# A change to a kernel

A Trainium2 kernel in raw Bass. Each change is traced through the code before it is run; then its result is given, and at the end why.

## The inputs

From the reference program:

~~~python
D_MODEL = 1024
BATCH = 1
SEQ = 512
DEPTH = 2
N_ATTN_HEADS = 4
QK_NOPE_DIM = 128
QK_ROPE_DIM = 64
QK_HEAD_DIM = QK_NOPE_DIM + QK_ROPE_DIM
V_HEAD_DIM = 128
Q_RANK = 256
KV_RANK = 128
ATTN_WIDTH = N_ATTN_HEADS * V_HEAD_DIM
ROPE_THETA = 10000.0
Q_BLOCK = 128
CONV_CH = 512
CONV_WIDTH = 31
CONV_PAD = CONV_WIDTH // 2
D_MIX = ATTN_WIDTH + CONV_CH
IN_WIDTH = Q_RANK + KV_RANK + QK_ROPE_DIM + 2 * CONV_CH
N_EXPERTS = 16
CAPACITY_FACTOR = 2
EXPERT_FF = 1024
N_MOD = 6
EPS = 1e-6
DEPTH_2 = 1
N_MEM = 256
CHUNK = 128
A_GROUPS = 8
A_WIDTH = 1024
A_GROUP_DIM = A_WIDTH // A_GROUPS
B_HEADS = 10
B_WIDTH = 1280
B_HEAD_DIM = B_WIDTH // B_HEADS
CONV_WIDTH_2 = 4
LRU_C = 8.0
C_HEADS = 4
C_HEAD_DIM = 256
C_WIDTH = C_HEADS * C_HEAD_DIM
N_BRANCH = 3
IN_WIDTH_2 = 2 * A_WIDTH + 2 * B_WIDTH + C_WIDTH + N_BRANCH * D_MODEL
SPLIT_POINTS = (A_WIDTH, 2 * A_WIDTH, 2 * A_WIDTH + B_WIDTH, 2 * A_WIDTH + 2 * B_WIDTH,
                2 * A_WIDTH + 2 * B_WIDTH + C_WIDTH)
def setup_inputs(seed=0):
    out = dict(first_inputs(seed))
    for name, value in second_inputs(seed + 1).items():
        if name != "x":
            out[name + "_2"] = value
    return out
def setup_inputs(seed=0):
    import zlib
    import numpy as np
    out = dict(_drawn_inputs(seed))
    spreads = {}
    factors = {'q_latent_g': 8.0,
     'kv_latent_g': 3.834,
     'q_head_g': 7.658,
     'k_head_g': 7.41,
     'conv_b': 5.205,
     'conv_norm_b': 8.0}
    for name, (base, spread) in spreads.items():
        noise = np.random.default_rng([zlib.crc32(name.encode()), seed]).standard_normal(out[name].shape)
        drawn = base * np.exp(spread * noise) if base else spread * noise
        out[name] = __import__('jax').numpy.asarray(drawn.astype(out[name].dtype))
    for name, factor in factors.items():
        out[name] = (out[name] * factor).astype(out[name].dtype)
    return out
~~~

## The kernel

This version passes the check below. Parts that the changes do not touch are left out, as marked.

~~~python
import math
from contextlib import ExitStack
import concourse.bass as bass
from concourse import mybir
F32 = mybir.dt.float32
I32 = mybir.dt.int32
ALU = mybir.AluOpType
ACT = mybir.ActivationFunctionType
AX_X = mybir.AxisListType.X
P = 128
D = 1024
KT = D // P
S = 512
TT = S // P
DEPTH = 2
N_MOD = 6
# ... lines 17 to 19 left out
CONV_CH, TAPS = 512, 31
CT = CONV_CH // P
PAD = TAPS // 2
YW = S + 2 * PAD
EXPERTS, CAP = 16, 64
# ... lines 25 to 33 stand in the diff
TABLES = 5 * TT * D + 2 * HEADS * QK + HEADS * (NOPE + VD)
# ... lines 35 to 40 left out
N1G, N2G, ADA, QLG, KVG, CB, CNG, CNB, QHG, KHG, QRG, KRG, NVEC = 0, 8, 16, 64, 66, 67, 71, 75, 79, 80, 81, 82, 83
SHIFT1, SCALE1, GATE1, SHIFT2, SCALE2, GATE2 = (m * KT for m in range(N_MOD))
C_IDENT, C_ROT, C_SLOT, C_PAIR, C_FREQ, C_PSLOT, C_EPS6, C_EPS5, C_ALL = 0, 128, 256, 384, 432, 433, 434, 435, 436
C_L1G, C_L1B, C_MG, C_MB = (C_ROT + i * 8 for i in range(4))
GROUP = 32
FR = mybir.dt.float32r
class Steps:
    def __init__(self, engine, semaphore):
        self.engine, self.semaphore, self.count = engine, semaphore, 0
    def __call__(self, instruction):
        self.count += 1
        instruction.then_inc(self.semaphore, 1)
    def settle(self):
        self.engine.wait_ge(self.semaphore, self.count)
# ... lines 55 to 62 left out
def input_columns():
    first = Q_RANK + KV_RANK + ROPE
    return [c0 + c * P for c in range(CT) for c0 in (first + CONV_CH, first)] + [0, P, Q_RANK, Q_RANK + KV_RANK]
def input_weights(region, i):
    if i < 2 * CT:
        at = (i + 8) % 12 * KT * P
        return region[:, at:at + KT * P].rearrange("p (k n) -> p k n", k=KT)
    first = Q_RANK + KV_RANK + ROPE
    rest = region[:, TT * D:TT * D + KT * first].rearrange("p (k n) -> p k n", k=KT)
    c0 = input_columns()[i]
# ... lines 73 to 79 stand in the diff
def ada_landed(c, n):
    place = ADA_PLACES[c]
    return 16 * ADA_PLACES.count(place) * n + 16 * (ADA_PLACES[:c].count(place) + 1)
def vector_rows(M):
    return (M["hy"][:, 6 * S + i * P:6 * S + (i + 1) * P] for i in range(2))
def load_rows(sp, A, M, n, ahead):
    rowsA, rowsB = vector_rows(M)
    def at(name):
        return A[name][bass.ds(n, 1)]
    row = 0
    for name, count in (("norm1_g", KT), ("norm2_g", KT), ("b_ada", N_MOD * KT), ("q_latent_g", 2), ("kv_latent_g", 1),
                        ("conv_b", CT), ("conv_norm_g", CT), ("conv_norm_b", CT)):
        sp.dma_start(rowsA[row:row + count, :], at(name).rearrange("a (k p) -> (a k) p", p=P)).then_inc(ahead["rows"], 16)
        row += count
    sp.dma_start(rowsA[QHG:QHG + 1, :], at("q_head_g")[:, 0:NOPE]).then_inc(ahead["rows"], 16)
    sp.dma_start(rowsA[KHG:KHG + 1, :], at("k_head_g")[:, 0:NOPE]).then_inc(ahead["rows"], 16)
    for r, name in ((QRG, "q_head_g"), (KRG, "k_head_g")):
        sp.dma_start(rowsA[r:r + 1, :].rearrange("p (a n) -> p a n", a=2),
                     at(name)[:, NOPE:QK].unsqueeze(1).to_broadcast([1, 2, ROPE])).then_inc(ahead["rows"], 16)
    sp.dma_start(rowsB[0:TAPS * CT, :], at("conv_w").rearrange("a t (c p) -> (a t c) p", p=P)).then_inc(ahead["rows"], 16)
def load_ada(sp, A, M, n, c, ahead):
    w_ada = A["w_ada"][bass.ds(n, 1)].rearrange("a (k p) n -> p (a k) n", p=P)
    sp.dma_start(first_rows(M, c), w_ada[:, 2 * c:2 * c + 2, 0:4 * HALF]).then_inc(ahead["ada"][c], 16)
# ... lines 103 to 132 left out
def prologue(nc, A, sem, M):
    ahead = dict(tables=sem("tables_out"), rows=sem("ahead_rows"), ada=[sem(f"ada_in{i}") for i in range(4)],
                 slot_in=[sem(f"slot_in{i}") for i in range(SLOTS)], rows_in2=sem("rows_in2"), rows2=M["scr"][:, 3, 0:2 * P], chunk=[first_mixer_chunk(M, i) for i in range(SLOTS)], mem=tuple(memory_halves(M)), halves=first_halves(M))
    ps, const, xT = M["ps"], M["const"], M["xT"]
    ident = const[:, C_IDENT:C_IDENT + P]
    x_tok, scr = M["ring"][:, 0:TT * D].rearrange("p (t d) -> p t d", t=TT), M["scr"]
    c_rows, ones = M["one_hot_T"][:, 0:P], M["ones"]
# ... lines 140 to 144 left out
    x_turned, c_turned, x_kept, c_act, ones_set = (
        sem(n) for n in ("x_turned", "c_turned", "x_kept", "c_act", "ones_set"))
    angle_ready, p_step, p_act, p_sq = sem("angle_ready"), sem("p_step"), sem("p_act"), sem("p_sq")
    sq = M["hy"][:, KT * S:2 * KT * S].rearrange("p (k n) -> p k n", k=KT)
    with nc.Block() as block:
# ... lines 150 to 192 left out
        def _(dve):
# ... lines 194 to 214 left out
            dve.tensor_scalar(cos, turns, -1.0, PI / 2, ALU.mult, ALU.add).then_inc(angle_ready, 1)
# ... lines 216 to 222 left out
def layer(nc, A, sem, M, l, ahead):
    ps, const, xT, ring, scr = M["ps"], M["const"], M["xT"], M["ring"], M["scr"]
# ... lines 225 to 227 left out
    ones = M["ones"]
    pair = const[:, C_PAIR:C_PAIR + 3 * GROUP // 2]
    cos, sin = ring[:, TABLES:TABLES + S], ring[:, TABLES + S:TABLES + 2 * S]
    hy, h_tok, one_hot_T = M["hy"], M["h_tok"], M["one_hot_T"]
# ... lines 232 to 234 left out
    rin = hy[:, KT * S:2 * KT * S].rearrange("p (k n) -> p k n", k=2 * HEADS)
# ... lines 236 to 241 stand in the diff
    w_in_high = [M["one_hot_T_r"][:, i * KT * P:(i + 1) * KT * P].rearrange("p (k n) -> p k n", k=KT) for i in range(3)]
# ... lines 243 to 247 left out
    w_in, w_in_low = ([input_weights(M[n], i) for i in range(IN_TILES)] for n in ("ring", "ring_r"))
    w_out = ring[:, 3 * CHUNK:5 * CHUNK].rearrange("p (k n) -> p k n", k=KT)
# ... lines 250 to 263 left out
    w_r = h_tok[:, CT * YW:CT * YW + KT * GROUP].rearrange("p (k n) -> p k n", k=KT)
# ... lines 265 to 292 left out
    x_e, sg, hid = (scr[:, 0, :], hy[:, 7 * S:8 * S]), scr[:, 1, :], scr[:, 2, :]
# ... lines 294 to 299 left out
    h_high3 = M["one_hot_T_r"][:, 0:CHUNK].rearrange("p (t d) -> p t d", t=TT)
# ... lines 301 to 308 stand in the diff
    pad_zero, proj, act_proj, dve_proj = (sem(n) for n in ("pad_zero", "proj", "act_proj", "dve_proj"))
    lat_sq, lat_ss, lat_root, lat_inv, lat_bc, lat_ready = (sem(n) for n in ("lat_sq", "lat_ss", "lat_root", "lat_inv", "lat_bc", "lat_ready"))
    qk_mm, qk_ev, rot_mm, roped, head_ss, head_root, head_cols, kd_ready, kb_mm, qk_ready = (
        sem(n) for n in ("qk_mm", "qk_ev", "rot_mm", "roped", "head_ss", "head_root", "head_cols", "kd_ready", "kb_mm", "qk_ready"))
    s_done, nm_ready, exp_done, inv_ready, prob_ready, t_done, pt_ev, pv_done, pv_ev = (
        sem(n) for n in ("s_done", "nm_ready", "exp_done", "inv_ready", "prob_ready", "t_done", "pt_ev", "pv_done", "pv_ev"))
    conv_tap, cmean, cdev, csq, cvar, croot, cinv, cbc, cnorm, cmix = (
        sem(n) for n in ("conv_tap", "cmean", "cdev", "csq", "cvar", "croot", "cinv", "cbc", "cnorm", "cmix"))
    wout_done, x1_ready = sem("wout_done"), sem("x1_ready")
    r_mm, rT_kept, r_done, r_sub, r_exp, aff_ready, affT_done, htok_mm, htok_ev, htok_low, rank_ready, rankT_done = (
        sem(n) for n in ("r_mm", "rT_kept", "r_done", "r_sub", "r_exp", "aff_ready", "affT_done", "htok_mm", "htok_ev", "htok_low", "rank_ready", "rankT_done"))
# ... lines 320 to 323 left out
        sem(n) for n in ("chunk_used", "s_built", "xe_mm", "xe_ready", "st_mm", "st_free", "sg_ready", "hid_ready", "hidT_mm", "hidT_ready", "ye_free"))
    ye_hi_ready, ye_lo_ready, out_done, x2_ready = (sem(n) for n in ("ye_hi_ready", "ye_lo_ready", "out_done", "x2_ready"))
    d_step, t_sq = sem("d_step"), sem("t_sq")
    mem_in, mem_step, mem_var, mem_root, mem_norm, mem_mm, mem_vec, memT_ready, memT_split, kv_split = (
        sem(n) for n in ("mem_in", "mem_step", "mem_var", "mem_root", "mem_norm", "mem_mm", "mem_vec", "memT_ready", "memT_split", "kv_split"))
# ... lines 329 to 336 left out
    def at(name):
        return A[name][bass.ds(l, 1)]
    with nc.Block() as block:
        @block.sync
        def _(sp):
            w_ada = at("w_ada").rearrange("a (k p) n -> p (a k) n", p=P)
# ... lines 343 to 353 stand in the diff
                else:
                    sp.wait_ge(ahead["tables"], 16)
# ... lines 356 to 369 stand in the diff
                w = w.rearrange("a e (h p k) n -> h p (a e k) n", h=2, k=4)
# ... lines 371 to 375 left out
            sp.wait_ge(cmix, CT)
# ... lines 377 to 409 left out
        def _(pool):
# ... lines 411 to 413 left out
            pool.wait_ge(ada_used, 4)
# ... lines 415 to 420 stand in the diff
                pool.tensor_tensor(h_low3[:, i // 2, cs], h_tok3[:, i // 2, cs], h_high3[:, i // 2, cs].bitcast(F32), ALU.subtract).then_inc(htok_low, 1)
# ... lines 422 to 428 left out
        def _(pe):
# ... lines 430 to 438 left out
            def sum_and_route(kt):
                pe.wait_ge(n_sq, kt + 1)
                grouped_sum(0, 0, scr[:, kt % 4, :], kt == 0, kt == KT - 1).then_inc(n_ss, 1)
# ... lines 442 to 444 left out
                for g in range(TT):
                    mm = pe.matmul(ps[GROUP * g:GROUP * (g + 1), 1, 0:P], w_rs[:, kt, :], xT[:, kt, g * P:(g + 1) * P], start=(kt == 0), stop=(kt == KT - 1))
                mm.then_inc(r_mm, 1)
# ... lines 448 to 460 stand in the diff
                for k in range(2):
                    kt = 2 * c + k
                    for n in range(4):
                        for g in range(4):
                            at_column = HALF * n + P * g
                            mm = pe.matmul(ps[GROUP * g:GROUP * (g + 1), n, 0:P], c_rep[:, kt, :], piece[:, k, at_column:at_column + P],
# ... lines 467 to 473 stand in the diff
            pe.wait_ge(n_inv, 1)
# ... lines 475 to 478 left out
            for c in range(4):
                ada_turn(c, 4)
            pe.wait_ge(vec_ready, 2)
            for at_tile, i in enumerate(IN_ORDER):
# ... lines 483 to 497 left out
                if at_tile >= 2:
                    pe.wait_ge(w_in_ready, at_tile + 1)
                    w_high = w_in_high[at_tile % 3]
                    w_low = w_in_low[i if i < IN_TILES - 1 else 2 * CT]
                    for kt in range(KT):
                        pe.matmul(ps[:, bank, :], w_high[:, kt, :], h_high[:, kt, :], start=(kt == 0), stop=False)
# ... lines 504 to 525 stand in the diff
            def rotate(i, bank):
                pe.matmul(ps[:, bank, :], rot, krg[:] if i == 0 else qr[:, i - 1, :], start=True, stop=True).then_inc(rot_mm, 1)
            def token_vectors(i):
                for n, vector in enumerate((smod[:, KT:2 * KT], mod[:, SHIFT2:SHIFT2 + KT])):
                    out = ps[GROUP * i:GROUP * (i + 1), 7, GROUP + KT * n:GROUP + KT * (n + 1)].rearrange("p (h k) -> p k h", h=2)
                    for k in range(4):
                        pe.matmul(out[:, k, :], every_fourth[:, k, :], vector.rearrange("p (h g) -> p g h", h=2)[:, i, :], start=True, stop=True)
            def router_bias(kts):
# ... lines 534 to 542 stand in the diff
                if i == 5:
                    pe.wait_ge(dve_proj, CT)
# ... lines 545 to 557 left out
                else:
# ... lines 559 to 569 stand in the diff
                        small.then_inc(r_bias_mm, 1)
# ... lines 571 to 624 left out
            for i in range(4 * HEADS + 3):
# ... lines 626 to 648 left out
                if i >= 6 and i % TT == 2:
# ... lines 650 to 652 left out
                        pe.wait_ge(pv_ev, h)
# ... lines 654 to 670 stand in the diff
                for n, kt in enumerate(MIX_ORDER):
# ... lines 672 to 799 left out
            def turn_memory(kt):
                bank, col = MEM_AT[kt]
# ... lines 802 to 827 left out
                    grouped_sum(SQ_SUM, 0, x_sq[:, dt, :], dt == 0, dt == KT - 1)
# ... lines 829 to 839 stand in the diff
                    act.wait_ge(w_in_in[i // 2], 32 if i < 2 * CT else 16)
                if at_tile >= 3:
                    act.wait_ge(proj, at_tile - 2)
                if i < IN_TILES - 1:
                    act.activation(high, w_in[i], ACT.Copy).then_inc(w_in_split, 1)
                else:
                    act.activation(high.rearrange("p k (a n) -> p k a n", a=2),
# ... lines 847 to 852 stand in the diff
                act.activation(hT[:, kt, :], hT[:, kt, :], ACT.Identity, bias=mod[:, SHIFT1 + kt:SHIFT1 + kt + 1],
                               scale=smod[:, kt:kt + 1]).then_inc(h_ready, 1)
# ... lines 855 to 860 stand in the diff
                if i < 2 * CT and i % 2 == 0:
# ... lines 862 to 869 stand in the diff
                    act.activation(cq[:, n, :] if n < 2 else ckv, ps[:, bank, :], ACT.Copy).then_inc(act_proj, 1)
                if i == 11:
                    act.activation(sqs[:, 10, :], ps[:, bank, :], ACT.Square)
# ... lines 873 to 878 stand in the diff
                        act.activation(root2[:, n * P:(n + 1) * P], ps[:, 6, n * P:(n + 1) * P], ACT.Sqrt, bias=eps, scale=1.0 / width).then_inc(lat_root, 1)
            for i in range(10):
                act.wait_ge(qk_mm, i + 1)
                src = ps[:, i % 6, :]
                if i < 6 and i % 3 < 2:
                    h = 2 * (i // 3) + i % 3
                    act.activation(sqs[:, h, :], src, ACT.Square)
                    act.activation(qn[:, h, :], src, ACT.Identity, scale=vec[:, QHG:QHG + 1]).then_inc(qk_ev, 1)
                elif i < 6:
                    act.activation(sqs[:, 4 + i // 3, :], src, ACT.Square)
                    act.activation(qr[:, i // 3, :], src, ACT.Identity, scale=vec[:, QRG:QRG + 1]).then_inc(qk_ev, 1)
# ... lines 890 to 895 stand in the diff
            for t, bank in enumerate(V_BANKS):
                act.wait_ge(qk_mm, 10 + t + 1)
                act.activation(V[:, t, :], ps[:, bank, :], ACT.Copy).then_inc(qk_ev, 1)
            act.activation(scr[:, 3, 0:1], eps, ACT.Exp)
            for i in range(4 * HEADS + 4):
                if i < 4 * HEADS:
# ... lines 902 to 904 left out
                    act.activation(prob[:, i % 3, :], ps[:, i % 3, :], ACT.Exp, bias=nmx[:, i:i + 1], scale=rqs[:, i:i + 1],
                                   accum_out=rsum[:, i:i + 1]).then_inc(exp_done, 1)
                if 1 <= i <= 4 * HEADS:
                    act.wait_ge(inv_ready, i)
                    act.activation(prob[:, (i - 1) % 3, :], prob[:, (i - 1) % 3, :], ACT.Copy, scale=rrs[:, i - 1:i]).then_inc(prob_ready, 1)
                j = i - 2
                if 0 <= j < 4 * HEADS:
                    act.wait_ge(t_done, j + 1)
# ... lines 913 to 928 stand in the diff
                    for c in range(CT):
                        act.wait_ge(cnorm, c + 1)
                        act.activation(mix[:, HEADS + c, :], acc[:, c, :], ACT.Silu, bias=vec[:, CNB + c:CNB + c + 1], scale=vec[:, CNG + c:CNG + c + 1]).then_inc(cmix, 1)
                        act.wait_ge(cmix, c + 1)
                        act.activation(mix_high[:, HEADS + c, :], mix[:, HEADS + c, :], ACT.Copy).then_inc(mix_split, 1)
                if i >= 7 and i % TT == 3:
                    h = (i - 7) // TT
                    act.wait_ge(pv_done, h + 1)
                    act.activation(mix_high[:, h, :], ps[:, 5, :], ACT.Copy).then_inc(mix_split, 1)
                    act.activation(mix[:, h, :], ps[:, 5, :], ACT.Copy).then_inc(pv_ev, 1)
            act.activation(root[:, 0:1], eps, ACT.Sqrt)
            for kt in range(KT):
# ... lines 941 to 943 left out
                act.activation(scr[:, kt % 4, :], xT[:, kt, :], ACT.Square).then_inc(n_sq, 1)
            act.wait_ge(r_done, 1)
            act.activation(x_rms, ps[:, 1, P:2 * P].rearrange("p (t n) -> p t n", t=TT)[:, :, 0], ACT.Sqrt, bias=eps, scale=1.0 / D).then_inc(n_root, 1)
# ... lines 947 to 993 left out
            if l > DEPTH - 2:
                act.wait_ge(ahead["slot_in"][0], 16)
                act.activation(kv_high, h_tok[:, 0:SLOT], ACT.Copy).then_inc(kv_split, 1)
                act.wait_ge(mem_mm, 1)
                act.activation(const[:, C_MG:C_MG + 2 * KT], ps[:, 6, MEM:MEM + 2 * KT], ACT.Copy).then_inc(mem_vec, 1)
                act.wait_ge(mem_vec, 1)
                for kt in range(KT):
                    bank, col = MEM_AT[kt]
                    act.wait_ge(mem_mm, (kt + 1) // 2 + 1)
                    act.activation(memT[:, kt, :], ps[:, bank, col:col + MEM], ACT.Identity, bias=mem_bias[:, kt:kt + 1], scale=mem_gain[:, kt:kt + 1]).then_inc(memT_ready, 1)
                    act.wait_ge(memT_ready, kt + 1)
                    act.activation(memT_high[:, kt, :], memT[:, kt, :], ACT.Copy).then_inc(memT_split, 1)
        @block.vector
        def _(dve):
            step = Steps(dve, d_step)
            dve.wait_ge(rowsT_done, 1)
            dve.tensor_copy(vec[:], ps[:, 5, 0:NVEC]).then_inc(vec_ready, 1)
            dve.wait_ge(rowsT_done, 2)
            dve.tensor_copy(convw[:], ps[:, 7, 0:TAPS * CT]).then_inc(vec_ready, 1)
            dve.tensor_copy(c_rep, M["c_col"][:].unsqueeze(2).to_broadcast([P, KT, GROUP])).then_inc(c_spread, 1)
            dve.wait_ge(n_root, 1)
            dve.reciprocal(root, root).then_inc(n_inv, 1)
            dve.wait_ge(n_bc, 1)
# ... lines 1017 to 1027 stand in the diff
                last = [0] * CT
                for n, (c, t) in enumerate(tap_order()):
                    w, src = convw[:, t * CT + c:t * CT + c + 1], ypad[:, c, t:t + S]
                    if t == 0:
                        dve.wait_ge(dve_proj, c + 1)
                        op = dve.tensor_scalar(acc[:, c, :], src, w, vec[:, CB + c:CB + c + 1], ALU.mult, ALU.add)
# ... lines 1034 to 1039 left out
            def w_in_rest(at_tile):
# ... lines 1041 to 1048 left out
                else:
                    dve.wait_ge(proj, IN_ORDER.index(2 * CT) + 1)
                    dve.tensor_tensor(w_in_low[2 * CT].rearrange("p k (a n) -> p k a n", a=2), w_in[i].unsqueeze(2).to_broadcast([P, KT, 2, ROPE]),
# ... lines 1052 to 1057 left out
            w_in_rest(2)
# ... lines 1059 to 1068 stand in the diff
                    dve.wait_ge(lat_root, 2)
                    dve.reciprocal(root2, root2).then_inc(lat_inv, 1)
                if at_tile == 11:
                    dve.wait_ge(act_proj, 6)
                    dve.wait_ge(lat_bc, 2)
                    for n in range(2):
                        dve.scalar_tensor_tensor(cq[:, n, :], cq[:, n, :], vec[:, QLG + n:QLG + n + 1], ps[:, 7, :], ALU.mult, ALU.mult).then_inc(lat_ready, 1)
                    dve.scalar_tensor_tensor(ckv, ckv, vec[:, KVG:KVG + 1], ps[:, 6, :], ALU.mult, ALU.mult).then_inc(lat_ready, 1)
                if i < 2 * CT and i % 2 == 1:
# ... lines 1078 to 1083 left out
                for _ in range(TAPS_IN_TILE[at_tile]):
                    next(conv)
                if at_tile == 6:
# ... lines 1087 to 1093 stand in the diff
                step(dve.tensor_tensor(rin[:, 6, :], ps[:, ROT_BANKS[i], :], sin, ALU.mult))
                step(dve.tensor_tensor(x, x, cos, ALU.mult))
                step.settle()
# ... lines 1097 to 1102 stand in the diff
                next(conv)
            dve.wait_ge(head_cols, 1)
            step(dve.reciprocal(rqk, ps[:, 7, :].rearrange("p (n k) -> p n k", k=GROUP // 2)[:, :, 0]))
# ... lines 1106 to 1125 left out
            for i in range(4 * HEADS + 1):
# ... lines 1127 to 1140 left out
                    mix_rest(i // TT - 2)
# ... lines 1142 to 1164 stand in the diff
            for dt in range(KT):
                dve.wait_ge(wout_done, dt + 1)
                dve.scalar_tensor_tensor(xT[:, dt, :], ps[:, dt, :], mod[:, GATE1 + dt:GATE1 + dt + 1], xT[:, dt, :], ALU.mult, ALU.add).then_inc(x1_ready, 1)
# ... lines 1168 to 1180 left out
            dve.tensor_tensor(lg[:], lg[:], mx[:, 0:TT].unsqueeze(2).to_broadcast([P, TT, EXPERTS]), ALU.subtract).then_inc(r_sub, 1)
# ... lines 1182 to 1272 left out
    M = dict(ps=ctx.enter_context(nc.psum_tensor("ps", [P, 8, 512], F32)))
# ... lines 1274 to 1276 left out
        M[name] = ctx.enter_context(nc.sbuf_tensor(name, shape, F32))
    return M
def memory1(nc, ctx, M):
    M = dict(M)
# ... lines 1281 to 1285 left out
    for name, shape in dict(
        **shared, scr=[P, 4, S],
        krg=[P, S], c_col=[P, KT], vec=[P, NVEC], convw=[P, TAPS * CT],
        mod=[P, N_MOD * KT], smod=[P, 2 * KT], stat=[P, 112],
# ... lines 1290 to 1292 left out
        M[name] = ctx.enter_context(nc.sbuf_tensor(name, shape, F32))
# ... lines 1294 to 1296 left out
MEM_AT = ((6, 0), (7, 0), (7, MEM), (6, 0), (6, MEM), (7, 0), (7, MEM), (1, 0))
# ... lines 1298 to 1315 left out
def second(nc, A, sem, M, ahead_of):
    ps, const, xT, ones = M["ps"], M["const"], M["xT"], M["ones"]
    ident = const[:, C_IDENT:C_IDENT + P]
    eps = const[:, C_EPS5:C_EPS5 + 1]
    flat, u, v, ob, wT, vec, lru = (M[n] for n in ("tmp", "u", "v", "ob", "wT", "vec2", "lru"))
# ... lines 1321 to 1351 left out
        sem(n) for n in ("rows_turned", "vec2_ready", "bc_in", "wab_in", "ws_in", "kv_out", "kv_back"))
    mean_kept, mean_bc = sem("mean_kept"), sem("mean_bc")
    w_split, w_ready, x_split, x_ready, u_split, u_low_ready, ob_split, ob_low_ready, y_split, y_low_ready, x_whole = (
        sem(n) for n in ("w_split", "w_ready", "x_split", "x_ready", "u_split", "u_low_ready", "ob_split", "ob_low_ready", "y_split", "y_low_ready", "x_whole"))
# ... lines 1356 to 1358 left out
        sem(n) for n in ("bz_mm", "bz_ev", "xc_ready", "bg_mm", "bg_ev", "at_ready", "m2_ready", "mult_ready", "ob_ready", "lru_ready", "pads_zero"))
# ... lines 1360 to 1362 left out
        sem(n) for n in ("v_mm", "v_biased", "v_gelu", "v_var", "v_root", "v_ready", "u_mm", "u_ready", "sp_mm", "oa_ready"))
# ... lines 1364 to 1366 left out
        sem(n) for n in ("cs_done", "cnm_ready", "cexp_done", "cdiag_ready", "ct_done", "cpt_ev", "cpv_done", "oc_ready"))
# ... lines 1368 to 1433 left out
    with nc.Block() as block:
# ... lines 1435 to 1458 left out
        def _(pool):
# ... lines 1460 to 1462 left out
            def low(i, dst, src, high):
                pool.wait_ge(w_split, i)
                for a in range(0, dst.shape[1], 2):
                    part = pool.tensor_tensor(dst[:, a:a + 2], src[:, a:a + 2], high[:, a:a + 2].bitcast(F32), ALU.subtract)
# ... lines 1467 to 1701 left out
        def _(act):
            step = Steps(act, a2_step)
            def col(n):
# ... lines 1705 to 1774 left out
            for h in range(B_HEADS):
# ... lines 1776 to 1806 left out
                if h - 1 in V_SLOTS:
                    n = V_SLOTS.index(h - 1)
                    for t in range(TT):
                        act.wait_ge(v_biased, TT * n + t + 1)
                        part = v3[:, t, n * 2 * P:(n + 1) * 2 * P]
# ... lines 1812 to 1895 left out
        def _(dve):
            step = Steps(dve, d2_step)
            def col(n):
# ... lines 1899 to 2138 left out
def sparse(nc, A, sem, M):
    ps, const, xT, ones = M["ps"], M["const"], M["xT"], M["ones"]
# ... lines 2141 to 2149 left out
    at, V = 0, {}
# ... lines 2151 to 2173 left out
        sem(n) for n in ("group_ready", "rank_mm", "count_mm", "tg_ready", "disp_ready", "disp_mm", "idx_ready", "dest_ready"))
# ... lines 2175 to 2180 left out
        sem(n) for n in ("sg_ready3", "hid_ready3", "hidT_mm3", "hidT_ready3", "hidT_low3", "y_kept"))
# ... lines 2182 to 2193 left out
    with nc.Block() as block:
# ... lines 2195 to 2376 left out
        def _(act):
            def col(n):
# ... lines 2379 to 2592 left out
    M = dict(M)
# ... lines 2594 to 2598 left out
        M[name] = ctx.enter_context(nc.sbuf_tensor(name, shape, F32))
    for name, shape in dict(ring3_high=[P, RING * SLOT], xg_high=[P, 2, KT, P], xg_low=[P, 2, KT, P], hidT_high=[P, 2, 2, P], hidT_low=[P, 2, 2, P]).items():
        M[name] = ctx.enter_context(nc.sbuf_tensor(name, shape, FR))
    for name, shape in dict(xtok=[P, TT, D], route=[P, sum(ROUTE.values())], w_r2=[P, KT, GROUP], xg=[P, 2, D], yt=[P, 2, D], sg3=[P, 2, FF2],
                            hid3=[P, 2, FF2], hidT=[P, 2, 2, P], rows3=[P, 2 * D]).items():
        M[name] = ctx.enter_context(nc.sbuf_tensor(name, shape, F32))
# ... lines 2605 to 2607 left out
    M = dict(M)
# ... lines 2609 to 2613 left out
        M[name] = ctx.enter_context(nc.sbuf_tensor(name, shape, F32))
    for name, shape in dict(w_high=[P, SLOTS * SLOT], x_high=[P, KT, S], act_high=[P, KT, S]).items():
        M[name] = ctx.enter_context(nc.sbuf_tensor(name, shape, FR))
    for name, shape in dict(lru=[P, 6, B_HEADS], small=[P, 112], vec2=[P, NV2]).items():
        M[name] = ctx.enter_context(nc.sbuf_tensor(name, shape, F32))
# ... lines 2619 to 2621 left out
        M = memory(nc, ctx)
# ... lines 2623 to 2648 left out
def constants():
    import numpy as np
    c = np.zeros((P, C_ALL), np.float32)
    part = np.arange(P)
# ... lines 2653 to 2681 left out
~~~

## The check

Each version is built for the chip and then run in the instruction-level simulator with its race detector on. The run must end, and the outputs must be finite and agree with the reference within bounds. A version can fail by a data race, a semaphore race, a deadlock, NaN or inf, wrong values, a read of memory that it has not written, or a refusal by the build. The simulator fills memory that was never written with NaN and refuses most reads of bytes that still belong to an earlier tile.

## Change 1, to the kernel above

~~~diff
--- before.py
+++ after.py
@@ -25,9 +25,9 @@
 PAIRS = EXPERTS // 2
 IN_ORDER = (0, 1, 2, 3, 4, 5, 8, 9, 10, 11, 6, 7)
 ALONE = 14
-TAPS_IN_TILE = (0, 5, 9, 9, 10, 10, 10, 10, 6, 1, 5, 4)
-TAPS_IN_HEADS = (16, 8)
-TAPS_IN_STEP = (3, 3, 2, 4, 3, 4, 2)
+TAPS_IN_TILE = (0, 5, 7, 8, 8, 8, 8, 8, 7, 1, 4, 4)
+TAPS_IN_HEADS = (20, 9)
+TAPS_IN_STEP = (3, 3, 3, 3, 3, 3, 3, 3, 3)
 EARLY_OUT = 6
 HALF = 512
 EPS = 1e-6
@@ -73,7 +73,8 @@
     return rest[:, :, c0:c0 + min(P, first - c0)]
 X_SUM, SQ_SUM = 4, 6
 FIRST_ORDER = (SQ_SUM,) + tuple(kt for kt in range(KT) if kt != SQ_SUM)
-ADA_PLACES = (0, 1, 2, 3, 0, 1, 2, 0, 1, 2, 0, 1)
+ADA_PLACES = (0, 1, 2, 3, 0, 1, 2, 1, 0, 1, 0, 1)
+ADA_CHUNK = (6, 7, 8, 9, 4, 5, 10, 11)
 def ada_place(M, i):
     region = M["h_tok"] if i == 3 else M["ring"][:, (3 + i) * TT * D:]
     return region[:, 0:TT * D].rearrange("p (k n) -> p k n", k=KT)
@@ -236,6 +237,9 @@
     vec, convw, mod, smod = (M[n] for n in ("vec", "convw", "mod", "smod"))
     CHUNK = TT * D
     ada = [ada_place(M, i) for i in ADA_PLACES]
+    spare = ring[:, 2 * CHUNK - HALF:2 * CHUNK]
+    ada_acc = [spare, one_hot_T[:, 3 * KT * P:3 * KT * P + HALF]] * 2 + [spare, scr[:, 2, :], scr[:, 1, :], scr[:, 2, :]]
+    SUM_AT = [(6, 2 * P + 8 * k) for k in range(4)] + [(7, 2 * GROUP), (7, 2 * GROUP + 8), (7, 0), (7, 8)]
     ada_row_all = one_hot_T[:, CHUNK:CHUNK + 4 * P].rearrange("p (c n) -> p c n", c=4)
     ada_row = [one_hot_T[:, CHUNK + i * P:CHUNK + (i + 1) * P] for i in range(4)]
     c_rep = one_hot_T[:, CHUNK + 4 * P:CHUNK + 4 * P + KT * GROUP].rearrange("p (k n) -> p k n", k=KT)
@@ -301,8 +305,9 @@
     h_low3 = M["h_tok_r"][:].rearrange("p (t d) -> p t d", t=TT)
     rowsT_done, vec_ready, ada_in = sem("rowsT_done"), sem("vec_ready"), ahead["ada"]
     c_spread, ada_used, ada_rows, ada_cols, mod_ready = (sem(n) for n in ("c_spread", "ada_used", "ada_rows", "ada_cols", "mod_ready"))
+    ada_step, ada_made = sem("ada_step"), sem("ada_made")
     w_in_in = {piece: sem(f"w_in_in{piece}") for piece in range(CT + 1)}
-    uq_in, w_out_in, w_r_in = sem("uq_in"), sem("w_out_in"), sem("w_r_in")
+    uq_in, w_out_in = sem("uq_in"), [sem(f"w_out_in{i}") for i in range(2)]
     w_in_first, w_in_split, w_in_ready, h_split, h_low_ready, w_out_split, w_out_ready, mix_split, mix_ready = (
         sem(n) for n in ("w_in_first", "w_in_split", "w_in_ready", "h_split", "h_low_ready", "w_out_split", "w_out_ready", "mix_split", "mix_ready"))
     n_sq, n_ss, n_root, n_inv, n_bc, n_xn, h_ready = (sem(n) for n in ("n_sq", "n_ss", "n_root", "n_inv", "n_bc", "n_xn", "h_ready"))
@@ -343,11 +348,15 @@
             w = at("w_in").rearrange("a (k p) n -> p (a k) n", p=P)
             def ada_chunk(c):
                 before = max(b for b in range(c) if ADA_PLACES[b] == ADA_PLACES[c])
-                sp.wait_ge(ada_used, before + 1)
-                sp.dma_start(ada[c], w_ada[:, :, HALF * c:HALF * (c + 1)]).then_inc(ada_in[ADA_PLACES[c]], 16)
+                if before < 4:
+                    sp.wait_ge(ada_used, before + 1)
+                else:
+                    sp.wait_ge(ada_made, before - 3)
+                at_column = HALF * ADA_CHUNK[c - 4]
+                sp.dma_start(ada[c], w_ada[:, :, at_column:at_column + HALF]).then_inc(ada_in[ADA_PLACES[c]], 16)
             load_input(sp, A, M, l, w_in_in)
             ada_chunk(4)
-            for piece, then in ((2, (5,)), (CT, (6,)), (3, range(7, 12))):
+            for piece, then in ((2, (5,)), (CT, (6,)), (3, (7, 8))):
                 if piece < CT:
                     for i in (2 * piece, 2 * piece + 1):
                         sp.dma_start(w_in[i], w[:, :, in_cols[i]:in_cols[i] + P]).then_inc(w_in_in[piece], 16)
@@ -356,14 +365,17 @@
                     sp.dma_start(ring[:, CHUNK:CHUNK + KT * first].rearrange("p (k n) -> p k n", k=KT), w[:, :, 0:first]).then_inc(w_in_in[piece], 16)
                 for c in then:
                     ada_chunk(c)
-            sp.wait_ge(ada_used, 12)
+            sp.wait_ge(ada_made, 3)
             sp.dma_start(w_uq, at("w_uq").rearrange("a (k p) n -> p (a k) n", p=P)).then_inc(uq_in, 16)
             sp.dma_start(w_ukv, at("w_ukv").rearrange("a p n -> p (a n)")).then_inc(uq_in, 16)
             sp.dma_start(ring[:, TABLES:TABLES + 2 * S], A["rope"]).then_inc(uq_in, 16)
-            sp.dma_start(w_r[:, :, 0:EXPERTS], at("w_router").rearrange("a (k p) n -> p (a k) n", p=P)).then_inc(w_r_in, 16)
+            sp.dma_start(w_r[:, :, 0:EXPERTS], at("w_router").rearrange("a (k p) n -> p (a k) n", p=P)).then_inc(uq_in, 16)
+            for c in range(9, 12):
+                ada_chunk(c)
             w = at("w_out").rearrange("a (k p) n -> p (a k) n", p=P)
             for k in range(0, KT, 4):
-                sp.dma_start(w_out[:, k:k + 4], w[:, k:k + 4]).then_inc(w_out_in, 16)
+                sp.wait_ge(ada_made, 7 + k // 4)
+                sp.dma_start(w_out[:, k:k + 4], w[:, k:k + 4]).then_inc(w_out_in[k // 4], 16)
             def load(e, j):
                 name, half = ("w_gate", "w_up", "w_down")[j // 2], j % 2
                 w = A[name][bass.ds(l, 1), bass.ds(e, 1)]
@@ -415,6 +427,26 @@
             pool.memset(w_r[:, :, EXPERTS:GROUP], 0.0)
             pool.memset(ypad[:, :, 0:PAD], 0.0)
             pool.memset(ypad[:, :, PAD + S:YW], 0.0).then_inc(pad_zero, 1)
+            step = Steps(pool, ada_step)
+            c_col = M["c_col"]
+            for k, acc_k in enumerate(ada_acc):
+                piece = ada[4 + k]
+                pool.wait_ge(ada_in[ADA_PLACES[4 + k]], ada_landed(4 + k, l))
+                for kt in range(4, KT):
+                    step(pool.tensor_scalar(piece[:, kt, :], piece[:, kt, :], c_col[:, kt:kt + 1], None, ALU.mult))
+                step.settle()
+                pool.wait_ge(ada_rows, k + 2)
+                step(pool.tensor_tensor(piece[:, 0:4, :], piece[:, 0:4, :], piece[:, 4:8, :], ALU.add))
+                step.settle()
+                step(pool.tensor_tensor(piece[:, 0:2, :], piece[:, 0:2, :], piece[:, 2:4, :], ALU.add))
+                step.settle()
+                if 2 <= k <= 4:
+                    pool.wait_ge(ada_cols, 4 + k - 1)
+                if k == 5:
+                    pool.wait_ge(lat_ss, 3)
+                if k == 7:
+                    pool.wait_ge(ada_cols, 4 + 6)
+                pool.tensor_tensor(acc_k, piece[:, 0, :], piece[:, 1, :], ALU.add).then_inc(ada_made, 1)
             for i in range(2 * TT):
                 pool.wait_ge(htok_ev, i + 1)
                 cs = slice((i % 2) * HALF, (i % 2 + 1) * HALF)
@@ -448,13 +480,12 @@
             pe.wait_ge(ahead["rows"], 16 * 13 * (l + 1))
             pe.transpose(ps[:, 5, 0:NVEC], rowsA[0:NVEC, :], ident[0:NVEC, 0:NVEC]).then_inc(rowsT_done, 1)
             pe.transpose(ps[:, 7, 0:TAPS * CT], rowsB[0:TAPS * CT, :], ident[0:TAPS * CT, 0:TAPS * CT]).then_inc(rowsT_done, 1)
-            def ada_chunk(c, bank):
-                pe.wait_ge(ada_in[ADA_PLACES[c]], ada_landed(c, l))
-                for kt in range(KT):
-                    for g in range(4):
-                        mm = pe.matmul(ps[GROUP * g:GROUP * (g + 1), bank, 0:P], c_rep[:, kt, :], ada[c][:, kt, g * P:(g + 1) * P],
-                                       start=(kt == 0), stop=(kt == KT - 1))
-                mm.then_inc(ada_used, 1)
+            def ada_sums(k):
+                bank, col = SUM_AT[k]
+                pe.wait_ge(ada_made, k + 1)
+                for g in range(4):
+                    mm = pe.matmul(ps[:, bank, col + 2 * g:col + 2 * g + 2], ada_acc[k][:, g * P:(g + 1) * P], ones[:, 0:2], start=True, stop=True)
+                mm.then_inc(ada_cols, 1)
             def ada_first(c):
                 pe.wait_ge(ada_in[ADA_PLACES[c]], ada_landed(c, l))
                 piece = first_rows(M, c)
@@ -467,7 +498,7 @@
                                            start=(kt == 0), stop=(kt == KT - 1))
                 mm.then_inc(ada_used, 1)
             def ada_turn(c, bank):
-                pe.wait_ge(ada_rows, 1 if c < 4 else c - 2)
+                pe.wait_ge(ada_rows, 1)
                 pe.transpose(ps[:, bank, (c % 4) * P:(c % 4 + 1) * P], ada_row[c % 4], ident).then_inc(ada_cols, 1)
             pe.wait_ge(c_spread, 1)
             ada_first(0)
@@ -504,22 +535,15 @@
                         pe.matmul(ps[:, bank, :], w_high[:, kt, :], h_low[:, kt, :], start=False, stop=False)
                         mm = pe.matmul(ps[:, bank, :], w_low[:, kt, :], h_high[:, kt, :], start=False, stop=(kt == KT - 1))
                     mm.then_inc(proj, 1)
-                c = 4 + at_tile
-                if 5 <= c <= 12:
-                    if c == 5:
-                        pe.wait_ge(n_xn, KT)
-                    if c == 9:
-                        pe.wait_ge(mod_ready, 2)
-                    ada_turn(c - 1, 7)
-                if c < 12:
-                    ada_chunk(c, 6)
+                if at_tile in (4, 6, 8, 9):
+                    ada_sums((4, 6, 8, 9).index(at_tile))
                 if at_tile == 9:
-                    pe.wait_ge(ada_rows, 9)
                     for k in range(3):
                         pe.wait_ge(lat_sq, k + 1)
                         grouped_sum(6, P * (k // 2), scr[:, k, :], k != 1, k != 0).then_inc(lat_ss, 1)
                 if at_tile == 10:
-                    pe.wait_ge(mod_ready, 3)
+                    pe.wait_ge(mod_ready, 2)
+                    pe.wait_ge(n_xn, KT)
                     pe.wait_ge(lat_inv, 1)
                     broadcast(7, root2[:, 0:P]).then_inc(lat_bc, 1)
                     broadcast(6, root2[:, P:2 * P]).then_inc(lat_bc, 1)
@@ -534,9 +558,8 @@
                 for kt in kts:
                     mm = pe.matmul(ps[:, 7, 0:GROUP], mod[:, SHIFT2 + kt:SHIFT2 + kt + 1].to_broadcast([P, P]), w_r[:, kt, :], start=(kt == 0), stop=(kt == KT - 1))
                 return mm
-            pe.wait_ge(uq_in, 48)
+            pe.wait_ge(uq_in, 64)
             pe.wait_ge(lat_ready, 3)
-            pe.wait_ge(mod_ready, 3)
             for i in range(10):
                 if i < 5:
                     pe.wait_ge(act_proj, 4 + i)
@@ -559,11 +582,12 @@
                     h = i - 6
                     mm = pe.matmul(out, w_ukv[:, h * 2 * P:h * 2 * P + P], ckv, start=True, stop=True)
                 mm.then_inc(qk_mm, 1)
+                if i < 2:
+                    ada_sums(4 + i)
                 if i < TT:
                     token_vectors(i)
                 elif i < 8:
                     if i == TT:
-                        pe.wait_ge(w_r_in, 16)
                         pe.wait_ge(pad_zero, 1)
                     small = router_bias((2 * (i - TT), 2 * (i - TT) + 1))
                     if i == 7:
@@ -654,17 +678,20 @@
                     for kc in range(TT):
                         mm = pe.matmul(ps[:, 5, :], V[:, kc, h * VD:(h + 1) * VD], PT[:, kc, :], start=(kc == 0), stop=(kc == TT - 1))
                     mm.then_inc(pv_done, 1)
-                if i == 7:
+                if i in (2, 4):
+                    ada_sums(5 + i // 2)
+                if i == 10:
                     pe.wait_ge(conv_tap, CT * TAPS)
+                    pe.wait_ge(mod_ready, 3)
                     for c in range(CT):
                         mm = pe.matmul(ps[:, 7, :], ones[:], acc[:, c, :], start=(c == 0), stop=(c == CT - 1))
                     mm.then_inc(cmean, 1)
-                if i == 11:
+                if i == 14:
                     pe.wait_ge(csq, CT)
                     for c in range(CT):
                         mm = grouped_sum(7, 0, scr[:, c, :], c == 0, c == CT - 1)
                     mm.then_inc(cvar, 1)
-                if i == 13:
+                if i == 16:
                     pe.wait_ge(cinv, 1)
                     broadcast(7, scr[:, 0, 0:P]).then_inc(cbc, 1)
             for dt in range(KT):
@@ -829,11 +856,6 @@
         @block.scalar
         def _(act):
             act.activation(root, ps[:, SQ_SUM, 0:P], ACT.Sqrt, bias=eps, scale=1.0 / D).then_inc(n_root, 1)
-            def ada_kept(c, bank):
-                act.wait_ge(ada_used, c + 1)
-                if c >= 4:
-                    act.wait_ge(ada_cols, c - 3)
-                act.activation(ada_row[c % 4], ps[:, bank, 0:P], ACT.Copy).then_inc(ada_rows, 1)
             def w_in_split_tile(at_tile):
                 i, high = IN_ORDER[at_tile], w_in_high[at_tile % 3]
                 if i % 2 == 0 and i <= 2 * CT:
@@ -847,6 +869,12 @@
                                    w_in[i].unsqueeze(2).to_broadcast([P, KT, 2, ROPE]), ACT.Copy).then_inc(w_in_split, 1)
             act.wait_ge(ada_used, 4)
             act.activation(ada_row_all, ps[:, 0:4, 0:P], ACT.Copy).then_inc(ada_rows, 1)
+            def ada_scale(k):
+                piece = ada[4 + k]
+                act.wait_ge(ada_in[ADA_PLACES[4 + k]], ada_landed(4 + k, l))
+                for kt in range(4):
+                    part = act.activation(piece[:, kt, :], piece[:, kt, :], ACT.Copy, scale=M["c_col"][:, kt:kt + 1])
+                part.then_inc(ada_rows, 1)
             act.wait_ge(mod_ready, 1)
             for kt in range(KT):
                 act.wait_ge(n_xn, kt + 1)
@@ -855,6 +883,7 @@
                 act.wait_ge(h_ready, kt + 1)
                 act.activation(h_high[:, kt, :], hT[:, kt, :], ACT.Copy).then_inc(h_split, 1)
             w_in_split_tile(2)
+            ada_scale(0)
             for at_tile, i in enumerate(IN_ORDER):
                 act.wait_ge(proj, at_tile + 1)
                 bank = at_tile % 6
@@ -862,8 +891,6 @@
                     if i >= 2:
                         act.wait_ge(dve_proj, i // 2)
                     act.activation(sig, ps[:, bank, :], ACT.Sigmoid).then_inc(act_proj, 1)
-                if at_tile < 8:
-                    ada_kept(4 + at_tile, 6)
                 if 2 * CT <= i < 11:
                     n = i - 2 * CT
                     act.activation(scr[:, n, :], ps[:, bank, :], ACT.Square).then_inc(lat_sq, 1)
@@ -873,6 +900,8 @@
                     act.activation(krg[:], ps[:, bank, :], ACT.Identity, scale=vec[:, KRG:KRG + 1]).then_inc(act_proj, 1)
                 if at_tile + 3 < IN_TILES:
                     w_in_split_tile(at_tile + 3)
+                if at_tile in (1, 3, 5, 7, 10):
+                    ada_scale((0, 1, 3, 5, 7, 10).index(at_tile))
                 if at_tile == 9:
                     for n, width in enumerate((Q_RANK, KV_RANK)):
                         act.wait_ge(lat_ss, 3)
@@ -890,6 +919,8 @@
                 else:
                     act.activation(sqs[:, i, :], src, ACT.Square)
                     act.activation(kn[:, i - 6, :], src, ACT.Identity, scale=vec[:, KHG:KHG + 1]).then_inc(qk_ev, 1)
+                if i in (3, 9):
+                    ada_scale(6 if i == 3 else 7)
             act.activation(scr[:, 3, 1:2], eps, ACT.Sqrt)
             act.wait_ge(head_ss, 1)
             act.activation(head_rms, ps[:, 6, :], ACT.Sqrt, bias=eps, scale=1.0 / QK).then_inc(head_root, 1)
@@ -913,16 +944,16 @@
                     if j >= TT and j % TT == 0:
                         act.wait_ge(pv_done, j // TT)
                     act.activation(PT[:, :, (j % TT) * P:(j % TT + 1) * P], ps[:, 3 + j % 2, :].rearrange("p (c n) -> p c n", c=TT), ACT.Copy).then_inc(pt_ev, 1)
-                if i in (8, 9):
-                    for c in (2 * (i - 8), 2 * (i - 8) + 1):
+                if i in (11, 12):
+                    for c in (2 * (i - 11), 2 * (i - 11) + 1):
                         act.wait_ge(cdev, c + 1)
                         act.activation(scr[:, c, :], acc[:, c, :], ACT.Square).then_inc(csq, 1)
-                if i == 11:
+                if i == 14:
                     act.wait_ge(cvar, 1)
                     act.activation(scr[:, 0, 0:P], ps[:, 7, 0:P], ACT.Sqrt, bias=eps, scale=1.0 / CONV_CH).then_inc(croot, 1)
                 if 3 <= i < 3 + KT:
                     kt = i - 3
-                    act.wait_ge(w_out_in, 32)
+                    act.wait_ge(w_out_in[kt // 4], 16)
                     act.wait_ge(roped, 3)
                     act.activation(w_out_high[kt], w_out[:, kt, :], ACT.Copy).then_inc(w_out_split, 1)
                 if i == 4 * HEADS + 1:
@@ -1017,11 +1048,13 @@
             for kt in range(KT):
                 dve.tensor_tensor(hT[:, kt, :], xT[:, kt, :], ps[:, 7, :], ALU.mult).then_inc(n_xn, 1)
             dve.wait_ge(vec_ready, 2)
-            def modulation(r):
-                dve.wait_ge(ada_cols, 4 * r + 4)
-                return dve.tensor_tensor(mod[:, 16 * r:16 * (r + 1)], ps[:, 4 if r == 0 else 7, :].rearrange("p (n k) -> p n k", k=GROUP)[:, :, 0],
-                                         vec[:, ADA + 16 * r:ADA + 16 * (r + 1)], ALU.add)
-            step(modulation(0))
+            def modulation(at_mod, k, n):
+                bank, col = SUM_AT[k]
+                dve.wait_ge(ada_cols, 4 + k + n // 4)
+                return dve.tensor_tensor(mod[:, at_mod:at_mod + n], ps[:, bank, col:col + 2 * n].rearrange("p (n k) -> p n k", k=2)[:, :, 0],
+                                         vec[:, ADA + at_mod:ADA + at_mod + n], ALU.add)
+            dve.wait_ge(ada_cols, 4)
+            step(dve.tensor_tensor(mod[:, 0:2 * KT], ps[:, 4, :].rearrange("p (n k) -> p n k", k=GROUP)[:, :, 0], vec[:, ADA:ADA + 2 * KT], ALU.add))
             step.settle()
             dve.scalar_tensor_tensor(smod[:, 0:KT], mod[:, SCALE1:SCALE1 + KT], 1.0, vec[:, N1G:N1G + KT], ALU.add, ALU.mult).then_inc(mod_ready, 1)
             def convolve():
@@ -1059,10 +1092,8 @@
             dve.wait_ge(pad_zero, 1)
             conv = convolve()
             for at_tile, i in enumerate(IN_ORDER):
-                if at_tile == 4:
-                    modulation(1).then_inc(mod_ready, 1)
-                if at_tile == 9:
-                    step(modulation(2))
+                if at_tile == 10:
+                    step(modulation(SHIFT2, 0, 2 * KT))
                     step.settle()
                     dve.scalar_tensor_tensor(smod[:, KT:2 * KT], mod[:, SCALE2:SCALE2 + KT], 1.0, vec[:, N2G:N2G + KT], ALU.add, ALU.mult).then_inc(mod_ready, 1)
                 if at_tile == 10:
@@ -1087,7 +1118,7 @@
                     w_in_rest(9)
             for _ in range(TAPS_IN_HEADS[0]):
                 next(conv)
-            dve.wait_ge(uq_in, 48)
+            dve.wait_ge(uq_in, 64)
             ropes = (krg[:], qr[:, 0, :], qr[:, 1, :])
             for i, x in enumerate(ropes):
                 dve.wait_ge(rot_mm, i + 1)
@@ -1097,6 +1128,7 @@
                 dve.tensor_tensor(x, x, rin[:, 6, :], ALU.add).then_inc(roped, 1)
                 dve.wait_ge(roped, i + 1)
             dve.wait_ge(r_bias_mm, 1)
+            step(modulation(GATE1, 4, KT))
             step(dve.tensor_copy(rbias[:], ps[:, 7, 0:EXPERTS]))
             dve.tensor_copy(xmod[:], ps[:, 7, GROUP:GROUP + 2 * KT]).then_inc(r_bias_kept, 1)
             for _ in range(TAPS_IN_HEADS[1]):
@@ -1142,23 +1174,25 @@
                 if i < len(TAPS_IN_STEP):
                     for _ in range(TAPS_IN_STEP[i]):
                         next(conv)
+                if i == 6:
+                    modulation(GATE2, 6, KT).then_inc(mod_ready, 1)
                 if 7 <= i < 7 + KT:
                     kt = i - 7
                     dve.wait_ge(w_out_split, kt + 1)
                     dve.tensor_tensor(w_out_low[:, kt, :], w_out[:, kt, :], w_out_high[kt].bitcast(F32), ALU.subtract).then_inc(w_out_ready, 1)
                 if i == 10:
                     dve.tensor_tensor(w_rs, w_r, smod[:, KT:2 * KT].unsqueeze(2).to_broadcast([P, KT, GROUP]), ALU.mult).then_inc(r_scaled, 1)
-                if i in (7, 8):
+                if i in (10, 11):
                     dve.wait_ge(cmean, 1)
-                    for c in (2 * (i - 7), 2 * (i - 7) + 1):
+                    for c in (2 * (i - 10), 2 * (i - 10) + 1):
                         dve.scalar_tensor_tensor(acc[:, c, :], ps[:, 7, :], -1.0 / CONV_CH, acc[:, c, :], ALU.mult, ALU.add).then_inc(cdev, 1)
-                if i == 12:
+                if i == 15:
                     dve.wait_ge(croot, 1)
                     dve.reciprocal(scr[:, 0, 0:P], scr[:, 0, 0:P]).then_inc(cinv, 1)
-                if i in (14, 15):
+                if i == 16:
                     dve.wait_ge(cbc, 1)
                     dve.wait_ge(csq, CT)
-                    for c in (2 * (i - 14), 2 * (i - 14) + 1):
+                    for c in range(CT):
                         dve.tensor_tensor(acc[:, c, :], acc[:, c, :], ps[:, 7, :], ALU.mult).then_inc(cnorm, 1)
             for n in range(HEADS - 1, KT):
                 mix_rest(n)
~~~

### Trace

1. Hunks in order, no judgement.
   - Tap tables re-split.
   - ADA_PLACES changed, and ADA_CHUNK new.
   - New `spare`, `ada_acc` and `SUM_AT` (PSUM banks 6 and 7).
   - New semaphores `ada_step` and `ada_made`. `w_out_in` becomes two semaphores, and `w_r_in` folds into `uq_in`.
   - SP: chunk waits, chunks 9-11 moved later, `w_out` gated by `ada_made`.
   - Pool: scales rows 4-7 of each chunk and adds them down to `acc_k`.
   - PE: `ada_sums` replaces `ada_chunk`; waits on `n_xn` and `mod_ready` move; conv steps move from 7/11/13 to 10/14/16.
   - ACT: `ada_scale` replaces `ada_kept`; conv steps shift by 3.
   - DVE: `modulation` reads banks 6 and 7 at new places; conv steps shift.

2. Tap totals. TILE sums to 68, HEADS to 29, STEP to 27, which gives 124 = 4 × 31. The running count through tile 11 (68) lies under the old one (79), so no tap is asked for earlier than before. `conv_tap` is complete at DVE step 8, ahead of PE step 10.

3. Chunk slots. Chunks 4..11 use places 0,1,2,1,0,1,0,1. Chunk 7 follows chunk 5, so it waits `ada_made` 2, which is k=1. Chunk 8 waits 1, chunk 9 waits 4, chunk 10 waits 5, chunk 11 waits 6. Each is the Pool's last read of that place. `ada_landed(7, 0)` is 16·3 = 48 on place 1, after chunks 1 and 5. The counts agree.

4. Does anything in the ring overlap? The rest weights end at 4096 + 8·448 = 7680, and `spare` is 7680..8191. Input tiles occupy 0..4095 and 8192..12287, and place 0 starts at 12288. The tables end at 20480 + 1536 + 1024 + 1024 = 24064, inside place 2, whose only late chunk is 6 (k=2); SP waits `ada_made` 3. `w_out` halves are places 0 and 1, gated by 7 (chunk 10) and 8 (chunk 11). These close. Which other tensors reuse `spare` in the heads is left out.

5. Accumulator reuse. k=2,3,4 wait `ada_cols` 5,6,7, which are sums 0,1,2. k=5 writes `scr[:, 2]` after `lat_ss` 3. k=7 waits `ada_cols` 10, which is sum 5. Conv squares into `scr` wait `cdev`, behind `cmean`, behind PE's sums 6 and 7. Ordered.

6. ACT/Pool split. ACT scales rows 0-3 and increments `ada_rows`; Pool settles its own rows and waits `ada_rows >= k + 2`. Each later halving is settled. Operands are all SBUF, so Pool touches no PSUM. An ACT Copy with a pointer scale already occurs on `prob`.

7. Can it deadlock? ACT calls k=0 before the loop, k=1..5 at tiles 1,3,5,7,10, and k=6,7 after heads 3 and 9. Sum 3 (tile 9) needs k=3, which needs chunk 7, which needs k=1, scaled at tile 1; k=3 also needs sum 1 at tile 6. k=4 needs sum 2 at tile 8, which needs k=2, which needs sum 0 at tile 4. k=5 needs `lat_ss` 3 at tile 9, and chunk 9 needs k=3. k=7 needs sum 5 at head 1, which needs k=5. Nothing closes a cycle.

8. Conv steps. DVE 10 waits PE 10, ACT 11 waits DVE 10, PE 14 waits ACT 12, DVE 15 waits ACT 14, PE 16 waits DVE 15, and DVE 16 waits PE 16. ACT's `cnorm` wait is at 17. No printed wait of PE 16 needs a later DVE step; the loop heads are left out.

9. Values. Chunks 6-9 are mod columns 24..39, read by `modulation(SHIFT2, 0, 2 * KT)` at bank 6 columns 256..287 step 2, after `ada_cols` 8. Chunks 4,5 are GATE1 (16..23) and 10,11 GATE2 (40..47). Mapping is right. `uq_in` 64 covers four DMAs.

10. Bank 7. Sums 4,5 start groups there at heads 0 and 1, before `router_bias` opens its group at head 4, so no cleared bit hurts an open sum. The old reads of bank 7 end before `lat_ready` 3. GATE1 is read after `r_bias_mm` and before `r_bias_kept`. GATE2 is read before `mod_ready` 3, which PE awaits before `cmean`. The bank is handed over each time.

11. Bank 6: is it handed over as well? At tile 9 PE runs `ada_sums(3)`, whose increment brings `ada_cols` to 8, and goes on to
   `pe.wait_ge(lat_sq, k + 1)` / `grouped_sum(6, P * (k // 2), scr[:, k, :], ...)`.
   The removed line is `pe.wait_ge(ada_rows, 9)`, which held these sums until bank 6 had been emptied. `lat_sq` comes from ACT's squares at tiles 6,7,8 and says nothing of the DVE.
   The DVE reads bank 6 at tile 10 through `step(modulation(SHIFT2, 0, 2 * KT))`, waiting only `ada_cols` 8. Thus the DVE read of bank 6 and the three PE sums into bank 6 are both released by the same increment. No wait orders one before the other.

12. Do the disjoint columns save it? PE writes 0..255 and the DVE reads 256..287, so no byte is shared. The Trainium skill's PSUM page says two engines on one bank and quadrant at the same time collide, even at disjoint columns, and that the guard must be by bank. All four quadrants are involved on both sides.

13. A second partner. ACT at tile 9 waits `lat_ss` 3 and runs Sqrt on `ps[:, 6, n * P:(n + 1) * P]`. The DVE waits `lat_root` only after its modulation, so this read of bank 6 is also unordered with the DVE read. The same page counts read against read as a collision.

14. Does a later wait help? `pe.wait_ge(mod_ready, 2)` stands at tile 10, before `broadcast(6, ...)`. It protects only the broadcast; the sums at tile 9 come earlier. The DVE has no printed wait on `lat_ss`.

15. Weighing. Slots, values, counts and waits for progress hold in the printed code. The one fault found is bank 6 shared by PE (and ACT) and the DVE around tiles 9 and 10 with the handover removed. It is unordered on every schedule; whether the accesses meet in time depends on how far the DVE lags. The doubt is whether the detector judges by bank or by bytes. The forecast is a PSUM bank conflict, reported as a data race.

Verdict before the run: it fails with a data race (chance of passing: 39 in 100).

### Result

The version failed with a data race.

~~~text
PsumBankConflict: PSUM bank conflict (core 0): DVE READ(ps) and the earlier PE WRITE(ps) both use PSUM bank 6, partitions 0-31, and nothing orders them: the earlier instruction is PE instruction #468 and engine DVE is only synchronized with PE instructions through #459.
Prior Instruction I-945 :  PE Matmult wait:S[lat_sq]>=3 out=[dt.float32@ps_set+3200:[[4096, 32], [1, 128]]] in=[dt.float32@scr_set+1024:[[2048, 128], [1, 128]], dt.float32@ones_set:[[128, 128], [1, 32]]] start_tensor_calc=True stop_tensor_calc=True tile_size=(128, 32) tile_position=(0, 0) 
Current Instruction I-3075 : DVE TensorTensor wait:S[ada_cols]>=8 out=[dt.float32@mod_set+24:[[48, 128], [1, 16]]] in=[dt.float32@ps_set+3328:[[4096, 128], [2, 16]], dt.float32@vec_set+40:[[83, 128], [1, 16]]] op=AluOpType.add  update:S[d_step]++1
~~~

## Trying a fix

Step 11 found this fault: the DVE's `S[ada_cols]>=8` read of `ps` bank 6 is unordered with PE #468, the `S[lat_sq]>=3` sum. Step 13's ACT read is unordered too. Waiting for `lat_root` 2 before `modulation` orders both; restoring the PE wait covers neither directly.

~~~diff
--- before.py
+++ after.py
@@ -1094,4 +1094,5 @@
             for at_tile, i in enumerate(IN_ORDER):
                 if at_tile == 10:
+                    dve.wait_ge(lat_root, 2)
                     step(modulation(SHIFT2, 0, 2 * KT))
                     step.settle()
~~~

ACT raises `lat_root` to 2 only after `lat_ss` 3 and its own reads, so both partners finish first. The sums keep columns 256 to 287 intact, and `mod_ready` 2 still guards the broadcast. The DVE already needed this wait at the same tile, and PE issues the sums behind it at tile 9, before it waits `mod_ready` 2 at tile 10, so no cycle arises. The remaining risk is a hidden second fault: what reuses `spare` in the heads, or which bank the left-out key broadcasts use beside sums 6 and 7. Chance of passing: 72 in 100.

The patched version passed the check.

The pass confirms that ordering the DVE read after `lat_root` 2 is enough for this check; the patched version was not run on a chip. This cures the fault. It gives up the freedom of `modulation(SHIFT2, 0, 2 * KT)` to start before ACT's two Sqrt reads of bank 6 end. The older `dve.wait_ge(lat_root, 2)`, before the reciprocal, is now redundant. The run reported neither risk that the forecast guessed from left-out lines.

## Why change 1 failed

The rule that decides the case is that PSUM is guarded by bank and quadrant, not by bytes. It comes from the Trainium skill's PSUM page, so a chip is exposed too, even at disjoint columns.

Before the change, DVE read the SHIFT2/SCALE2 sums from bank 7, and `pe.wait_ge(ada_rows, 9)` held PE's sums until ACT had copied bank 6 out.

The trace in hindsight. Step 11 decided it, and step 12 settled that disjoint columns do not help; the failing run confirms that the detector judges by bank, the doubt left in step 15. One phrase of step 11 is wrong: the PE sums are not released by that increment, since PE does not wait on `ada_cols` there. They follow it in PE's program order and wait for `lat_sq`. The conclusion stands.

Step 13's second pair, ACT's Sqrt read against the DVE read, is real in the printed code but not named by the message; the patched version orders it through `lat_root`.

Step 10's "The bank is handed over each time" rests partly on left-out lines around sums 6 and 7, and steps 4 and 8 say that they leave lines unseen.

To carry over. When a result is moved into a PSUM bank that another engine's next instructions also write or read, check that those accesses are ordered with its read by bank and quadrant, even at disjoint columns, and look for what a removed wait used to guard.
